# A change to a kernel

A Trainium2 kernel in Tile for eight cores. Each change is traced through the code before it is run; then its result is given, and at the end why.

## The inputs

From the reference program:

~~~python
D_MODEL = 1024
BATCH = 1
SEQ = 1024
DEPTH = 2
DN_HEADS = 8
DN_DK = 64
DN_DV = 64
DN_CONV = 5
DN_CHUNK = 64
ATTN_HEADS = 8
ATTN_KV_HEADS = 2
ATTN_GROUP = ATTN_HEADS // ATTN_KV_HEADS
ATTN_HD = 64
WINDOW = 128
ATTN_BLOCK = 128
ATTN_SPAN = ATTN_BLOCK + 2 * WINDOW
D_FF = 4 * D_MODEL
NORM_EPS = 1e-6
DN_QK = DN_HEADS * DN_DK
DN_V = DN_HEADS * DN_DV
DN_CONV_CH = 2 * DN_QK + DN_V
ATTN_Q = ATTN_HEADS * ATTN_HD
ATTN_KV = ATTN_KV_HEADS * ATTN_HD
IN_SPLITS = (DN_QK, DN_QK, DN_V, DN_V, 4 * DN_HEADS, ATTN_Q, ATTN_KV, ATTN_KV, 2 * D_MODEL)
IN_COLS = 2 * DN_QK + 2 * DN_V + 4 * DN_HEADS + ATTN_Q + 2 * ATTN_KV + 2 * D_MODEL
kernel_name = "hybrid_gdn_swa_bidir_encoder"
_first_inputs = setup_float32
_narrow_inputs = setup_float32
~~~

The reference program's inputs, by name, type and shape, before any split over the cores:

~~~text
x: bfloat16 [1, 1024, 1024]
w_in: bfloat16 [2, 1024, 4896]
conv_w: bfloat16 [2, 5, 1536]
a_log: bfloat16 [2, 2, 8]
dt_bias: bfloat16 [2, 2, 8]
dn_norm_w: bfloat16 [2, 64]
attn_sink: bfloat16 [2, 8]
w_up_a: bfloat16 [2, 512, 1024]
w_up_b: bfloat16 [2, 512, 1024]
w_out: bfloat16 [2, 1024, 1024]
norm_mix_pre: bfloat16 [2, 1024]
norm_mix_post: bfloat16 [2, 1024]
norm_mlp_pre: bfloat16 [2, 1024]
norm_mlp_post: bfloat16 [2, 1024]
w_mlp_in: bfloat16 [2, 1024, 4096]
w_mlp_out: bfloat16 [2, 4096, 1024]
~~~

## The kernel

This version passes the check below.

~~~python
import numpy as np
import ml_dtypes
import concourse.bass as bass
from concourse import mybir
BF = mybir.dt.bfloat16
F16 = mybir.dt.float16
F32 = mybir.dt.float32
ALU = mybir.AluOpType
ACT = mybir.ActivationFunctionType
AX = mybir.AxisListType
ALL = ("core_a", "core_b", "hbm")
EPS = 1e-6
NEG = -30000.0
GROUPS = [list(range(8))]
LEVELS = (1, 2, 4, 8, 16, 32, 64)
def input_shard_spec():
    return {
        "x": (None, ALL, None),
        "a_log": (None, None, ALL),
        "dt_bias": (None, None, ALL),
        "attn_sink": (None, ALL),
    }
def _consts():
    i = np.arange(128)
    cols = {}
    cols["ident"] = np.eye(128)
    cols["triF"] = (i[:, None] <= i[None]).astype(float)
    cols["triB"] = (i[:, None] >= i[None]).astype(float)
    cols["m1F"] = (i[:, None] > i[None]).astype(float)
    cols["m1B"] = (i[:, None] < i[None]).astype(float)
    cols["ones"] = np.ones((128, 128))
    st = np.zeros((128, 128))
    st[np.arange(128), np.arange(128) % 64] = 1.0
    cols["stack"] = st
    for b in LEVELS[:-1]:
        src = np.array([c for c in range(128) if (c // b) % 2 == 0])
        f = ((i[:, None] // (2 * b)) == (src[None] // (2 * b))) & ((i[:, None] // b) % 2 == 1)
        dst = np.array([c for c in range(128) if (c // b) % 2 == 1])
        g = ((i[:, None] // (2 * b)) == (dst[None] // (2 * b))) & ((i[:, None] // b) % 2 == 0)
        cols["lv%d" % b] = np.concatenate([f, g], axis=1).astype(float)
    names = list(cols)
    arr = np.concatenate([cols[n] for n in names], axis=1).astype(ml_dtypes.bfloat16)
    q = np.arange(128)[:, None]
    kk = np.arange(384)[None] - 128
    dist = np.abs(q - kk)
    bias = np.stack([np.where(dist <= 128, -(2.0 ** -(h + 1)) * dist, NEG) for h in range(8)])
    return names, arr, bias.astype(ml_dtypes.bfloat16)
def kernel(tc, ins, outs):
    nc = tc.nc
    names, carr, barr = _consts()
    pid = nc.sync.partition_id()
    cdram = nc.inline_tensor(carr, name="consts")
    bdram = nc.inline_tensor(barr, name="abias")
    V, S, P, T = nc.vector, nc.scalar, nc.gpsimd, nc.tensor
    ev = [0]
    def evac(out, in_):
        ev[0] += 1
        if ev[0] % 2:
            S.copy(out, in_)
        else:
            V.tensor_copy(out, in_)
    from contextlib import ExitStack
    es = ExitStack()
    with es:
        es.enter_context(nc.allow_non_contiguous_dma(reason="small strided parameter loads"))
        cp = es.enter_context(tc.sbuf_pool(name="const", bufs=1))
        ring = es.enter_context(tc.sbuf_pool(name="ring", bufs=7))
        wp = es.enter_context(tc.sbuf_pool(name="winp", bufs=1))
        pp = es.enter_context(tc.psum_pool(name="ps", bufs=2))
        def bank(tag, bufs, dt):
            return pp.tile([128, 512 if dt == F32 else 1024], dt, name=tag, tag=tag, bufs=bufs)
        sm = lambda dt=F32: bank("sm", 4, dt)
        at = lambda dt=F32: bank("at", 4, dt)
        x = cp.tile([128, 1024], F32, name="x")
        xb = cp.tile([128, 1024], BF, name="xb")
        nc.sync.dma_start(out=xb[:], in_=ins["x"][0])
        call = cp.tile([128, len(names) * 128], BF, name="call")
        nc.sync.dma_start(out=call[:, 0:128], in_=cdram[:, 0:128])
        C = {n: call[:, i * 128:(i + 1) * 128] for i, n in enumerate(names)}
        ident = C["ident"]
        ident16 = cp.tile([128, 128], F16, name="ident16")
        mhalf = cp.tile([128, 1], F32, name="mhalf")
        V.memset(mhalf[:], -0.5)
        phalf = cp.tile([128, 1], F32, name="phalf")
        V.memset(phalf[:], 0.5)
        fence = cp.tile([1, 8], F16, name="fence")
        fence2 = cp.tile([1, 8], F16, name="fence2")
        abias = cp.tile([128, 384], BF, name="abias")
        pfull = {}
        def cpow(out, in_, e=None):
            e = (mhalf if e is None else e)[:]
            while e.ndim < len(in_.shape):
                e = e.unsqueeze(2)
            return P.tensor_tensor(out, in_, e.to_broadcast(list(in_.shape)), ALU.pow)
        def wring(src, dims, pool=None):
            nm = "ringw" if pool is None else "ringx"
            t = (pool or ring).tile([128, 4096], BF, name=nm, tag=nm, **({} if pool is None else {"bufs": 6}))
            v = t[:].rearrange("p (k c) -> p k c", k=dims)
            if src is not None:
                nc.sync.dma_start(out=v, in_=src)
            return v
        for l in range(2):
            w_in = ins["w_in"][l].rearrange("(k p) c -> p k c", p=128)
            wA = wp.tile([128, 8, 128], BF, name="wA")
            wB = wp.tile([128, 8, 128], BF, name="wB")
            wC = wp.tile([128, 8, 128], BF, name="wC")
            wD = wp.tile([128, 8, 68], BF, name="wD")
            h64 = pid * 64
            g64 = (pid // 4) * 64
            wcf = {}
            def col(nm):
                t = wp.tile([128, 8], BF, name="c_" + nm)
                nc.sync.dma_start(out=t[:], in_=ins[nm][l].rearrange("(k p) -> p k", p=128))
                u = wp.tile([128, 8], F32, name="f_" + nm)
                V.tensor_copy(u[:], t[:])
                wcf[nm] = u
            col("norm_mix_pre")
            nc.sync.dma_start(out=wD[:, :, 0:64], in_=w_in[:, :, bass.ds(g64 + 2720, 64)])
            for a in range(4):
                nc.sync.dma_start(out=wD[:, :, 64 + a:65 + a], in_=w_in[:, :, bass.ds(pid + 2048 + a * 8, 1)])
            small = wp.tile([128, 8], BF, name="small")
            nc.sync.dma_start(out=small[:, 0:2], in_=ins["a_log"][l].rearrange("d o -> o d").to_broadcast([128, 2]))
            nc.sync.dma_start(out=small[:, 2:4], in_=ins["dt_bias"][l].rearrange("d o -> o d").to_broadcast([128, 2]))
            nc.sync.dma_start(out=small[:, 4:5], in_=ins["attn_sink"][l:l + 1, :].to_broadcast([128, 1]))
            nc.sync.dma_start(out=small[64:128, 5:6], in_=ins["dn_norm_w"][l].rearrange("(p o) -> p o", o=1))
            nc.sync.dma_start(out=wA[:, :, 0:64], in_=w_in[:, :, bass.ds(h64 + 512, 64)])
            nc.sync.dma_start(out=wA[:, :, 64:128], in_=w_in[:, :, bass.ds(h64 + 1024, 64)])
            cw = wp.tile([128, 2, 5], BF, name="cw")
            cwr = ins["conv_w"][l].rearrange("t c -> c t")
            nc.sync.dma_start(out=cw[0:64, 0, :], in_=cwr[bass.ds(h64 + 512, 64), :])
            nc.sync.dma_start(out=cw[64:128, 0, :], in_=cwr[bass.ds(h64 + 1024, 64), :])
            nc.sync.dma_start(out=cw[0:64, 1, :], in_=cwr[bass.ds(h64, 64), :])
            if l == 0:
                nc.sync.dma_start(out=call[:, 128:], in_=cdram[:, 128:])
            def loads_bc():
                nc.sync.dma_start(out=wC[:, :, 0:64], in_=w_in[:, :, bass.ds(h64 + 2080, 64)])
                nc.sync.dma_start(out=wC[:, :, 64:128], in_=w_in[:, :, bass.ds(g64 + 2592, 64)])
                nc.sync.dma_start(out=wB[:, :, 0:64], in_=w_in[:, :, bass.ds(h64, 64)])
                nc.sync.dma_start(out=wB[:, :, 64:128], in_=w_in[:, :, bass.ds(h64 + 1536, 64)])
                if l == 0:
                    nc.sync.dma_start(out=abias[:], in_=bdram[bass.ds(pid, 1)].rearrange("o p f -> (o p) f"))
                col("norm_mlp_pre")
            gate_loads = lambda: [wring(w_in[:, :, 2848 + n * 512:2848 + (n + 1) * 512], 8) for n in range(4)]
            if l == 1:
                loads_bc()
                wg = gate_loads()
            V.memset(cw[64:128, 1, :], 0.0)
            V.memset(cw[64:128, 1, 2:3], 1.0)
            par = wp.tile([128, 8], F32, name="par")
            V.tensor_copy(par[:, 0:5], small[:, 0:5])
            V.tensor_scalar(par[64:128, 5:6], small[64:128, 5:6], 0.5, None, ALU.mult)
            hT = wp.tile([128, 8, 128], F16, name="hT")
            send = wp.tile([128, 1024], F16, name="send")
            recv = wp.tile([128, 8, 128], F16, name="recv")
            tg = wp.tile([128, 16, 128], F16, name="tg")
            with ExitStack() as es2:
                dp = es2.enter_context(tc.sbuf_pool(name="dnx%d" % l, bufs=1, reuse_waits="tile"))
                ips = ExitStack()
                ip = ips.enter_context(tc.sbuf_pool(name="inp%d" % l, bufs=1))
                src = xb if l == 0 else x
                ss = ip.tile([128, 2], F32, name="ss")
                junk = ip.tile([128, 1024], BF, name="junk")
                for hf in range(2):
                    S.activation(junk[:, hf * 512:(hf + 1) * 512], src[:, hf * 512:(hf + 1) * 512], ACT.Square,
                                 scale=1.0 / 32, accum_out=ss[:, hf:hf + 1])
                st = ip.tile([128, 2], F32, name="st")
                V.tensor_scalar(st[:, 0:1], ss[:, 0:1], ss[:, 1:2], EPS, ALU.add, ALU.add)
                pw = cpow(st[:, 1:2], st[:, 0:1])
                if l == 0:
                    V.tensor_copy(ident16[:], ident)
                xs = ip.tile([128, 1024], F16, name="xs")
                V.tensor_scalar(xs[:, 0:640], src[:, 0:640], st[:, 1:2], None, ALU.mult)
                S.activation(xs[:, 640:1024], src[:, 640:1024], ACT.Copy, scale=st[:, 1:2])
                w = wcf["norm_mix_pre"]
                pv0, pv1 = sm(F16), sm(F16)
                pv0 = pv0[:].rearrange("p (k t) -> p k t", k=8)
                pv1 = pv1[:].rearrange("p (k t) -> p k t", k=8)
                for k in range(8):
                    T.transpose((pv0 if k < 5 else pv1)[:, k, :], xs[:, k * 128:(k + 1) * 128], ident16[:])
                V.tensor_tensor(hT[:, 0:5, :], pv0[:, 0:5, :], w[:, 0:5].unsqueeze(2).to_broadcast([128, 5, 128]), ALU.mult)
                for k in range(5, 8):
                    S.activation(hT[:, k, :], pv1[:, k, :], ACT.Copy, scale=w[:, k:k + 1])
                hall = ip.tile([128, 8, 1024], F16, name="hall")
                with tc.collective(replica_groups=GROUPS, shared_outs=[hall[:]], sems=1) as cc:
                    (r_,) = cc.sems
                    cc.remote_dma_broadcast_einops(
                        hall[:], hT[:].rearrange("p k t -> p (k t)"), remote_sem=r_, repeat="R p f -> S p R f")
                    cc.wait_inc(r_, 16, acquire=[hall[:]])
                hk = hall[:].rearrange("p r (k t) -> p r k t", k=8)
                fi = nc.sync.dma_start(out=fence[:], in_=hall[0:1, 0, 0:8])
                with tc.issue_after(fi.ins):
                    if l == 0:
                        loads_bc()
                        wg = gate_loads()
                    wu = {i: wring(ins[nm][l].rearrange("(k p) c -> p k c", p=128), 4) for i, nm in ((1, "w_up_b"), (0, "w_up_a"))}
                    nw = {}
                    for nm in ("norm_mix_post", "norm_mlp_post"):
                        t = wp.tile([128, 1024], BF, name="r_" + nm)
                        nc.sync.dma_start(out=t[:], in_=ins[nm][l:l + 1, :].to_broadcast([128, 1024]))
                        nw[nm] = t
                if l == 0:
                    for d in range(2):
                        for hf in range(2):
                            for b in LEVELS[:-1]:
                                t = cp.tile([128, 4, 128], F16, name="pf%d_%d_%d" % (d, hf, b))
                                with tc.issue_after(pw.ins):
                                    (V if hf else P).tensor_copy(t[:], ident16[:].unsqueeze(1).to_broadcast([128, 4, 128]))
                                pfull[d, hf, b] = t
                def gates():
                    for n in range(4):
                        ps = at()
                        for j in range(4):
                            for k in range(8):
                                T.matmul(ps[:, j * 128:(j + 1) * 128], lhsT=wg[n][:, k, j * 128:(j + 1) * 128], rhs=hT[:, k, :],
                                         start=k == 0, stop=k == 7)
                        S.activation(tg[:, n * 4:(n + 1) * 4, :].rearrange("p k t -> p (k t)"), ps[:], ACT.Tanh, scale=0.5)
                if l == 1:
                    gates()
                def proj(w, hf, pool=sm):
                    ps = pool()
                    for k in range(8):
                        T.matmul(ps[:], lhsT=w[:, k, :], rhs=hk[:, hf * 4:(hf + 1) * 4, k, :], start=k == 0, stop=k == 7)
                    return ps
                bc = lambda ap, n: ap.unsqueeze(2).to_broadcast([ap.shape[0], ap.shape[1], n])
                fl = lambda t: t[:].rearrange("p c f -> p (c f)")
                TI, TT = [], []
                for d in range(2):
                    for lst, nm in ((TI, "TI"), (TT, "TT")):
                        t = dp.tile([128, 8, 128], F16, name="%s%d" % (nm, d))
                        V.tensor_copy(t[:], ident16[:].unsqueeze(1).to_broadcast([128, 8, 128]))
                        lst.append(t)
                raw = [ip.tile([128, 1028], F16, name="raw%d" % a) for a in range(2)]
                diag = ip.tile([128, 2, 5, 128], BF, name="diag")
                for a in range(2):
                    with tc.issue_after(pw.ins):
                        P.tensor_tensor(diag[:, a], ident.unsqueeze(1).to_broadcast([128, 5, 128]),
                                        cw[:, a, :].unsqueeze(2).to_broadcast([128, 5, 128]), ALU.mult)
                    V.memset(raw[a][:, 0:2], 0.0)
                    V.memset(raw[a][:, 1026:1028], 0.0)
                vat = dp.tile([128, 8, 64], F16, name="vat")
                gat = dp.tile([128, 8, 4], F32, name="gat")
                for hf in range(2):
                    psd = sm()
                    pd = psd[:].rearrange("p (t c) -> p t c", t=4)
                    for t in range(4):
                        for k in range(8):
                            T.matmul(pd[:, t, 0:68], lhsT=hk[:, hf * 4 + t, k, :], rhs=wD[:, k, :], start=k == 0, stop=k == 7)
                    V.tensor_copy(gat[:, hf * 4:hf * 4 + 4, :], pd[:, :, 64:68])
                    S.copy(vat[:, hf * 4:hf * 4 + 4, :], pd[:, :, 0:64])
                f = lambda nm, dt=F32: dp.tile([128, 2, 8], dt, name=nm)
                gv = gat[:].rearrange("p t a -> p a t")
                zz, az = f("zz"), f("az")
                V.tensor_tensor(zz[:], gv[:, 0:2, :], par[:, 2:4].unsqueeze(2).to_broadcast([128, 2, 8]), ALU.add)
                V.scalar_tensor_tensor(az[:], zz[:], -1.0, zz[:], ALU.mult, ALU.min)
                e1, l1, eb, bet, sp = f("e1"), f("l1"), f("eb"), f("bet"), f("sp")
                S.activation(e1[:], az[:], ACT.Exp)
                S.activation(l1[:], e1[:], ACT.Ln, bias=1.0)
                V.scalar_tensor_tensor(sp[:], zz[:], 0.0, l1[:], ALU.max, ALU.add)
                ea = dp.tile([128, 2], F32, name="ea")
                S.activation(ea[:], par[:, 0:2], ACT.Exp)
                g = f("g")
                V.scalar_tensor_tensor(g[:], sp[:], -1.0, ea[:].unsqueeze(2).to_broadcast([128, 2, 8]), ALU.mult, ALU.mult)
                g16, gw = f("g16", F16), f("gw")
                V.tensor_scalar(g16[:], g[:], -400.0, None, ALU.max)
                V.tensor_copy(gw[:], g16[:])
                S.activation(eb[:], gv[:, 2:4, :], ACT.Exp, scale=-1.0)
                V.tensor_scalar(eb[:], eb[:], 1.0, 1e30, ALU.add, ALU.min)
                V.reciprocal(bet[:], eb[:])
                nbt = f("nbt")
                V.tensor_scalar(nbt[:], bet[:], -1.0, None, ALU.mult)
                mb = {}
                def make_mb(bs):
                    for b in bs:
                        for d in range(2):
                            m_ = dp.tile([128, 8, 64], F16, name="mb%d_%d" % (d, b))
                            P.tensor_tensor(m_[:], C["lv%d" % b][:, d * 64:d * 64 + 64].unsqueeze(1).to_broadcast([128, 8, 64]),
                                            bc(nbt[:, d, :], 64), ALU.mult)
                            mb[d, b] = m_
                make_mb((1, 2, 4, 8, 16, 32))
                def silu2(a, hf, out, pool=sm):
                    ps = pool()
                    for tp in range(5):
                        T.matmul(ps[:], lhsT=diag[:, a, tp, :], rhs=raw[a][:, hf * 512 + tp:hf * 512 + tp + 512],
                                 start=tp == 0, stop=tp == 4)
                    th = ip.tile([128, 512], F32, name="th", bufs=2)
                    S.activation(th[:], ps[:], ACT.Tanh, scale=0.5)
                    V.scalar_tensor_tensor(out, th[:], 1.0, ps[:], ALU.add, ALU.mult)
                sA = dp.tile([128, 1024], F16, name="sA")
                for hf in range(2):
                    ps = proj(wA, hf)
                    (V.tensor_copy if hf else S.copy)(raw[0][:, 2 + hf * 512:2 + (hf + 1) * 512], ps[:])
                DT, aT, NT, Qe, Kh, Rm, GL = [], [], [], [], [], [], []
                for d in range(2):
                    gl = dp.tile([128, 8, 128], F16, name="GL%d" % d, tag="GL%d" % d)
                    for c in range(8):
                        V.tensor_scalar(gl[:, c, :], C[("m1F", "m1B")[d]], gw[:, d, c:c + 1], None, ALU.mult)
                    GL.append(gl)
                psg = at()
                for d, tri in ((0, "triF"), (1, "triB")):
                    T.matmul(psg[:, d * 8:d * 8 + 8], lhsT=C[tri], rhs=g16[:, d, :], start=True, stop=True)
                T.matmul(psg[:, 16:32], lhsT=C["ones"], rhs=fl(g16), start=True, stop=True)
                gct = dp.tile([128, 32], F32, name="gct")
                V.tensor_copy(gct[:], psg[:, 0:32])
                dk_, egc, etot, ek, nbe = f("dk_"), f("egc"), f("etot"), f("ek"), f("nbe")
                V.tensor_tensor(fl(dk_), gct[:, 16:32], gct[:, 0:16], ALU.subtract)
                S.activation(fl(egc), gct[:, 0:16], ACT.Exp)
                S.activation(fl(etot), gct[:, 16:32], ACT.Exp)
                S.activation(fl(ek), fl(dk_), ACT.Exp)
                V.tensor_tensor(nbe[:], nbt[:], egc[:], ALU.mult)
                for hf in range(2):
                    silu2(0, hf, sA[:, hf * 512:(hf + 1) * 512])
                for d in range(2):
                    dt_ = dp.tile([128, 1024], F16, name="DT%d" % d)
                    for hf in range(2):
                        ps = sm()
                        for c in range(4):
                            T.matmul(ps[:, c * 128:(c + 1) * 128], lhsT=GL[d][:, hf * 4 + c, :], rhs=C[("triF", "triB")[d]], start=True, stop=True)
                        S.activation(dt_[:, hf * 512:(hf + 1) * 512], ps[:], ACT.Exp)
                    DT.append(dt_)
                KV = dp.tile([128, 8, 128], F16, name="KV")
                s4 = dp.tile([128, 8], F32, name="s4")
                rho2 = dp.tile([128, 8], F32, name="rho2")
                irho = dp.tile([128, 8], F32, name="irho")
                for d in range(2):
                    NT.append(dp.tile([128, 8, 128], F16, name="NT%d" % d))
                    aT.append(dp.tile([128, 1024], F16, name="aT%d" % d))
                def sumsq(src, hf, out, eps):
                    sq = dp.tile([64, 512], BF, name="sq", tag="sq", bufs=2)
                    sl = slice(hf * 512, (hf + 1) * 512)
                    V.tensor_tensor(sq[:], src[0:64, sl], src[0:64, sl], ALU.mult)
                    psn = sm()
                    for c in range(4):
                        T.matmul(psn[:, c:c + 1], lhsT=sq[:, c * 128:(c + 1) * 128], rhs=C["ones"][0:64, 0:1], start=True, stop=True)
                    V.tensor_scalar(out[:, hf * 4:hf * 4 + 4], psn[:, 0:4], eps, None, ALU.add)
                def gram(rhs, hf, outs_):
                    ps = sm()
                    for c in range(4):
                        sl = slice(hf * 512 + c * 128, hf * 512 + (c + 1) * 128)
                        T.matmul(ps[:, c * 128:(c + 1) * 128], lhsT=sA[0:64, sl], rhs=rhs[0:64, sl], start=True, stop=True)
                    gs = dp.tile([128, 512], F16, name="gs", tag="gs", bufs=2)
                    if hf == 0:
                        for c in range(4):
                            S.activation(gs[:, c * 128:(c + 1) * 128], ps[:, c * 128:(c + 1) * 128], ACT.Copy,
                                         scale=rho2[:, hf * 4 + c:hf * 4 + c + 1])
                    else:
                        V.tensor_tensor(gs[:].rearrange("p (c f) -> p c f", c=4), ps[:].rearrange("p (c f) -> p c f", c=4),
                                        bc(rho2[:, hf * 4:hf * 4 + 4], 128), ALU.mult)
                    hs = slice(hf * 512, (hf + 1) * 512)
                    for d in range(2):
                        V.tensor_tensor(outs_[d][:, hs], gs[:], DT[d][:, hs], ALU.mult)
                for hf in range(2):
                    h4 = slice(hf * 4, hf * 4 + 4)
                    sumsq(sA, hf, s4, 4 * EPS)
                    V.reciprocal(rho2[:, h4], s4[:, h4])
                    gram(sA, hf, [fl(NT[d]) for d in range(2)])
                aq = dp.tile([64, 1024], F16, name="aq")
                ak = dp.tile([64, 1024], F16, name="ak")
                qz = dp.tile([128, 1024], F16, name="qz")
                zs = qz[64:128, :]
                for hf in range(2):
                    ps = proj(wC, hf, at)
                    sl = slice(hf * 512, (hf + 1) * 512)
                    S.activation(aq[:, sl], ps[0:64, :], ACT.Copy, scale=0.125)
                    V.tensor_copy(ak[:, sl], ps[64:128, :])
                for hf in range(2):
                    psK = sm(F16)
                    for c in range(4):
                        T.transpose(psK[:, c * 128:(c + 1) * 128], sA[:, hf * 512 + c * 128:hf * 512 + (c + 1) * 128], ident16[:])
                    (S.copy if hf else V.tensor_copy)(KV[:, hf * 4:hf * 4 + 4, :].rearrange("p c f -> p (c f)"), psK[:, 0:512])
                def exchange(hs):
                    with tc.collective(replica_groups=GROUPS, shared_outs=[recv[hs]], sems=1) as cc:
                        (r_,) = cc.sems
                        cc.remote_dma_broadcast_einops(
                            recv[hs], send[hs].rearrange("p (s t) -> p s t", s=8), remote_sem=r_, rearrange="R p S t -> S p R t")
                        cc.wait_inc(r_, 16, acquire=[recv[hs]])
                negm = dp.tile([128, 8], F32, name="negm")
                sums = dp.tile([128, 8], F32, name="sums")
                esk = dp.tile([128, 8], F32, name="esk")
                psO = at()
                def att_tile(t):
                    b0, b1 = max(t - 1, 0), min(t + 1, 7)
                    n = (b1 - b0 + 1) * 128
                    bo = (b0 - (t - 1)) * 128
                    ps = at()
                    T.matmul(ps[:, 0:n], lhsT=aq[:, t * 128:(t + 1) * 128], rhs=ak[:, b0 * 128:b0 * 128 + n], start=True, stop=False)
                    T.matmul(ps[:, 0:n], lhsT=ident, rhs=abias[:, bo:bo + n], start=False, stop=True)
                    c1 = slice(t, t + 1)
                    mx = dp.tile([128, 1], F32, name="mx", bufs=2)
                    V.tensor_reduce(mx[:], ps[:, 0:n], AX.X, ALU.max)
                    V.tensor_scalar(negm[:, c1], mx[:], par[:, 4:5], -1.0, ALU.max, ALU.mult)
                    pr = dp.tile([128, 384], F16, name="pr", bufs=2)
                    S.activation(pr[:, 0:n], ps[:, 0:n], ACT.Exp, bias=negm[:, c1], accum_out=sums[:, c1])
                    pst = at(F16)
                    for j in range(n // 128):
                        T.transpose(pst[:, j * 128:(j + 1) * 128], pr[:, j * 128:(j + 1) * 128], ident16[:])
                    pT = dp.tile([128, 384], F16, name="pT", bufs=2)
                    evac(pT[:, 0:n], pst[:, 0:n])
                    for j in range(n // 128):
                        T.matmul(psO[:, t * 64:(t + 1) * 64], lhsT=pT[:, j * 128:(j + 1) * 128], rhs=vat[:, b0 + j, :],
                                 start=j == 0, stop=j == n // 128 - 1)
                def att_end():
                    ei = S.activation(esk[:], negm[:], ACT.Exp, bias=par[:, 4:5])
                    with tc.issue_after(ei.ins):
                        S.preload_act_table_set("sqrt_and_others")
                    V.tensor_tensor(sums[:], sums[:], esk[:], ALU.add)
                    rden = dp.tile([128, 8], F32, name="rden")
                    V.reciprocal(rden[:], sums[:])
                    ob = dp.tile([128, 8, 64], F16, name="ob")
                    V.tensor_tensor(ob[:], psO[:].rearrange("p (c f) -> p c f", c=8), bc(rden[:], 64), ALU.mult)
                    pst = at(F16)
                    for c in range(8):
                        T.transpose(pst[0:64, c * 128:(c + 1) * 128], ob[:, c, :], ident16[:])
                    S.copy(send[0:64, :], pst[0:64, :])
                chains = [(d, hf) for hf in range(2) for d in range(2)]
                def halfcols(ap, b, odd):
                    return ap.rearrange("p c (m two b) -> p c m two b", two=2, b=b)[:, :, :, odd, :]
                def hc1(ap, b, odd):
                    return ap.rearrange("p (m two b) -> p m two b", two=2, b=b)[:, :, odd, :]
                for b in LEVELS[:-1]:
                    for d, hf in chains:
                        cs = slice(hf * 4, hf * 4 + 4)
                        ps = sm()
                        for c in range(4):
                            rhs = hc1(ident16[:], b, d) if b == 1 else hc1(TI[d][:, hf * 4 + c, :], b, d)
                            T.matmul(ps[:, c * 64:(c + 1) * 64], lhsT=NT[d][:, hf * 4 + c, :], rhs=rhs, start=True, stop=True)
                        pfi = V.tensor_tensor(halfcols(pfull[d, hf, b][:], b, d), ps[:, 0:256].rearrange("p (c m b) -> p c m b", c=4, b=b),
                                        mb[d, b][:, cs, :].rearrange("p c (m b) -> p c m b", b=b), ALU.mult)
                    for d, hf in chains:
                        pf = pfull[d, hf, b]
                        ps = sm()
                        for c in range(4):
                            o = ps[:, 256 + c * 64:256 + (c + 1) * 64]
                            tt = ident16[:] if b == 1 else TT[d][:, hf * 4 + c, :]
                            T.matmul(o, lhsT=pf[:, c, :], rhs=hc1(tt, b, 1 - d), start=True, stop=True)
                        if b < 32:
                            for c in range(4):
                                o = ps[:, c * 64:(c + 1) * 64]
                                ti = ident16[:] if b == 1 else TI[d][:, hf * 4 + c, :]
                                tt = ident16[:] if b == 1 else TT[d][:, hf * 4 + c, :]
                                T.matmul(o, lhsT=ident16[:], rhs=hc1(ti, b, d), start=True, stop=False)
                                T.matmul(o, lhsT=tt, rhs=hc1(pf[:, c, :], b, d), start=False, stop=True)
                        rr = lambda ap: ap.rearrange("p (c m b) -> p c m b", c=4, b=b)
                        cs = slice(hf * 4, hf * 4 + 4)
                        S.copy(halfcols(TT[d][:, cs, :], b, 1 - d), rr(ps[:, 256:512]))
                        if b < 32:
                            (V.tensor_copy if (d, hf) == (1, 1) else S.copy)(halfcols(TI[d][:, cs, :], b, d), rr(ps[:, 0:256]))
                    if b == 2:
                        with tc.issue_after(pfi.ins):
                            cpow(irho[:], s4[:], phalf)
                            for d in range(2):
                                V.tensor_tensor(DT[d][:].rearrange("p (c f) -> p c f", c=8), DT[d][:].rearrange("p (c f) -> p c f", c=8),
                                                C[("triF", "triB")[d]].unsqueeze(1).to_broadcast([128, 8, 128]), ALU.mult)
                            bv = dp.tile([128, 2, 8], F32, name="bv")
                            ek2 = dp.tile([128, 2, 8], F32, name="ek2")
                            for d in range(2):
                                V.scalar_tensor_tensor(bv[:, d, :], bet[:, d, :], 0.5, irho[:], ALU.mult, ALU.mult)
                                V.tensor_tensor(ek2[:, d, :], ek[:, d, :], rho2[:], ALU.mult)
                        for hf in range(2):
                            ps = proj(wB, hf, at)
                            S.copy(raw[1][:, 2 + hf * 512:2 + (hf + 1) * 512], ps[:])
                        for hf in range(2):
                            silu2(1, hf, qz[:, hf * 512:(hf + 1) * 512], at)
                        V.tensor_scalar(zs, zs, par[64:128, 5:6], None, ALU.mult)
                        ips.close()
                        lp = es2.enter_context(tc.sbuf_pool(name="dnl%d" % l, bufs=1, reuse_waits="tile"))
                    for t in {2: (0,), 4: (1, 2), 8: (3,), 16: (4, 5), 32: (6,)}.get(b, ()):
                        att_tile(t)
                IE = lp.tile([128, 8, 64], F32, name="IE")
                psQ = sm(F16)
                for c in range(8):
                    T.transpose(psQ[:, c * 64:(c + 1) * 64], qz[0:64, c * 128:(c + 1) * 128], ident16[0:64, 0:64])
                qtok = lp.tile([128, 8, 64], F16, name="qtok")
                S.copy(fl(qtok), psQ[:, 0:512])
                for d in range(2):
                    R_ = lp.tile([128, 8, 128], F16, name="R%d" % d)
                    P.tensor_tensor(R_[:, :, 0:64], KV[:, :, 64:128], bc(bv[:, d, :], 64), ALU.mult)
                    P.tensor_tensor(R_[:, :, 64:128], KV[:, :, 0:64], bc(nbe[:, d, :], 64), ALU.mult)
                    Rm.append(R_)
                    Kh.append(lp.tile([128, 8, 64], F16, name="Kh%d" % d))
                    Qe.append(lp.tile([128, 8, 64], F16, name="Qe%d" % d))
                for d in range(2):
                    hs = slice(d * 64, d * 64 + 64)
                    P.tensor_tensor(Kh[d][:], KV[:, :, 0:64], bc(ek2[:, d, :], 64), ALU.mult)
                    P.tensor_tensor(IE[hs], C["stack"][hs, 0:64].unsqueeze(1).to_broadcast([64, 8, 64]),
                                    bc(etot[hs, d, :], 64), ALU.mult)
                for d in range(2):
                    P.tensor_tensor(Qe[d][:], qtok[:], bc(egc[:, d, :], 64), ALU.mult)
                Xs = [lp.tile([128, 8, 128], F16, name="X%d" % d) for d in range(2)]
                Y = [lp.tile([128, 8, 128], F16, name="Y%d" % d) for d in range(2)]
                half = lambda d, far: slice(64, 128) if (d == 0) == far else slice(0, 64)
                for d, hf in chains:
                    nr, cs = half(d, False), slice(hf * 4, hf * 4 + 4)
                    ps = sm()
                    for c in range(4):
                        T.matmul(ps[nr, c * 128:(c + 1) * 128], lhsT=TT[d][nr, hf * 4 + c, nr], rhs=Rm[d][nr, hf * 4 + c, :], start=True, stop=True)
                    (S.copy if d == 0 else V.tensor_copy)(Xs[d][nr, cs, :].rearrange("p c f -> p (c f)"), ps[nr, :])
                for d, hf in chains:
                    nr, fr, cs = half(d, False), half(d, True), slice(hf * 4, hf * 4 + 4)
                    ps = sm()
                    for c in range(4):
                        T.matmul(ps[fr, c * 128:(c + 1) * 128], lhsT=NT[d][nr, hf * 4 + c, fr], rhs=Xs[d][nr, hf * 4 + c, :], start=True, stop=True)
                    if d == 0 and hf == 0:
                        for c in range(4):
                            S.activation(Y[d][fr, c, :], ps[fr, c * 128:(c + 1) * 128], ACT.Copy, scale=nbt[fr, d, c:c + 1])
                    else:
                        V.tensor_tensor(Y[d][fr, cs, :], ps[fr, :].rearrange("p (c f) -> p c f", c=4), bc(nbt[fr, d, cs], 128), ALU.mult)
                for d, hf in chains:
                    fr, cs = half(d, True), slice(hf * 4, hf * 4 + 4)
                    ps = sm()
                    for c in range(4):
                        o = ps[fr, c * 128:(c + 1) * 128]
                        T.matmul(o, lhsT=TT[d][fr, hf * 4 + c, fr], rhs=Rm[d][fr, hf * 4 + c, :], start=True, stop=False)
                        T.matmul(o, lhsT=TT[d][fr, hf * 4 + c, fr], rhs=Y[d][fr, hf * 4 + c, :], start=False, stop=True)
                    (V.tensor_copy if d == 1 and hf == 1 else S.copy)(Xs[d][fr, cs, :].rearrange("p c f -> p (c f)"), ps[fr, :])
                psa = sm()
                for d in range(2):
                    for c in range(8):
                        T.matmul(psa[d * 64:d * 64 + 64, c * 64:(c + 1) * 64], lhsT=Xs[d][:, c, 64:128], rhs=Kh[d][:, c, :],
                                 start=True, stop=True)
                AT = lp.tile([128, 8, 64], F16, name="AT")
                V.tensor_tensor(fl(AT), psa[:], fl(IE), ALU.add)
                St = lp.tile([128, 8, 64], F16, name="St")
                V.memset(St[0:64, 0, :], 0.0)
                V.memset(St[64:128, 7, :], 0.0)
                if l == 0:
                    gates()
                att_tile(7)
                psb = sm()
                for s in range(7):
                    for d in range(2):
                        c = s if d == 0 else 7 - s
                        T.matmul(psb[d * 64:d * 64 + 64, s * 64:s * 64 + 64], lhsT=Kh[d][:, c, :], rhs=Xs[d][:, c, 0:64], start=True, stop=True)
                Bs = lp.tile([128, 7, 64], F32, name="Bs")
                V.tensor_copy(fl(Bs), psb[:, 0:448])
                for s in range(7):
                    for d in range(2):
                        c = s if d == 0 else 7 - s
                        nxt = c + 1 if d == 0 else c - 1
                        hs = slice(d * 64, d * 64 + 64)
                        if s == 0:
                            V.tensor_copy(St[hs, nxt, :], Bs[hs, 0, :])
                        else:
                            ps = at()
                            T.matmul(ps[hs, 0:64], lhsT=AT[hs, c, :], rhs=St[hs, c, :], start=True, stop=True)
                            V.tensor_tensor(St[hs, nxt, :], ps[hs, 0:64], Bs[hs, s, :], ALU.add)
                att_end()
                exchange(slice(0, 64))
                for hf in range(2):
                    gram(qz, hf, [t[:] for t in aT])
                eq = dp.tile([128, 8], F32, name="eq")
                for hf in range(2):
                    sumsq(qz, hf, eq, 4 * EPS)
                V.tensor_scalar(eq[:], eq[:], 64.0 * EPS, None, ALU.mult)
                QT = lp.tile([128, 1024], F16, name="QT")
                for hf in range(2):
                    ps = sm()
                    for d in range(2):
                        for c in range(4):
                            o = ps[d * 64:d * 64 + 64, c * 128:(c + 1) * 128]
                            cc_ = hf * 4 + c
                            T.matmul(o, lhsT=Qe[d][:, cc_, :], rhs=ident16[:], start=True, stop=False)
                            T.matmul(o, lhsT=Xs[d][:, cc_, 64:128], rhs=aT[d][:, cc_ * 128:(cc_ + 1) * 128], start=False, stop=True)
                    evac(QT[:, hf * 512:(hf + 1) * 512], ps[:])
                stk = [wp.tile([128, 4, 128], F16, name="stk%d" % i) for i in range(2)]
                def stack(i):
                    rv = recv[64:128] if i == 0 else recv[0:64]
                    rv = rv.rearrange("p (j two) t -> p j two t", two=2)
                    for w_ in range(2):
                        V.tensor_copy(stk[i][w_ * 64:w_ * 64 + 64], rv[:, :, w_, :])
                def up(i, n):
                    ps = at()
                    for j in range(4):
                        for r in range(4):
                            T.matmul(ps[:, j * 128:(j + 1) * 128], lhsT=wu[i][:, r, n * 512 + j * 128:n * 512 + (j + 1) * 128],
                                     rhs=stk[i][:, r, :], start=r == 0, stop=r == 3)
                    tv = tg[:, i * 8 + n * 4:i * 8 + n * 4 + 4, :].rearrange("p k t -> p (k t)")
                    V.scalar_tensor_tensor(tv, tv, 1.0, ps[:], ALU.add, ALU.mult)
                stack(1)
                up(1, 0)
                up(1, 1)
                pso = sm()
                for c in range(8):
                    o = pso[:, c * 64:(c + 1) * 64]
                    sl = slice(c * 128, (c + 1) * 128)
                    T.matmul(o, lhsT=aT[0][:, sl], rhs=Xs[0][:, c, 0:64], start=True, stop=False)
                    T.matmul(o, lhsT=aT[1][:, sl], rhs=Xs[1][:, c, 0:64], start=False, stop=False)
                    T.matmul(o, lhsT=QT[:, sl], rhs=St[:, c, :], start=False, stop=True)
                osq = lp.tile([128, 8, 64], BF, name="osq")
                S.activation(fl(osq), pso[:], ACT.Square, scale=0.125)
                oss = lp.tile([128, 2, 8], F32, name="oss")
                V.tensor_reduce(oss[:, 0, :], osq[:], AX.X, ALU.add)
                V.tensor_tensor(oss[:, 0, :], oss[:, 0, :], eq[:], ALU.add)
                S.activation(oss[:, 1, :], oss[:, 0, :], ACT.Sqrt)
                V.reciprocal(oss[:, 1, :], oss[:, 1, :])
                on = lp.tile([128, 8, 64], F16, name="on")
                V.tensor_tensor(on[:], pso[:].rearrange("p (c f) -> p c f", c=8), bc(oss[:, 1, :], 64), ALU.mult)
                pst = sm(F16)
                for c in range(8):
                    T.transpose(pst[64:128, c * 128:(c + 1) * 128], on[:, c, :], ident16[:])
                V.tensor_tensor(send[64:128, :], pst[64:128, :], zs, ALU.mult)
                exchange(slice(64, 128))
            with tc.sbuf_pool(name="tok%d" % l, bufs=1) as tp:
                f2 = nc.sync.dma_start(out=fence2[:], in_=recv[64:65, 0, 0:8])
                wmi = ins["w_mlp_in"][l].rearrange("(k p) c -> p k c", p=128)
                mT = tp.tile([128, 8, 128], F16, name="mT")
                stack(0)
                for n in range(2):
                    up(0, n)
                    k4 = slice(n * 4, n * 4 + 4)
                    V.tensor_tensor(mT[:, k4, :], tg[:, k4, :], tg[:, 8 + n * 4:12 + n * 4, :], ALU.add)
                psm = [at(), at()]
                for n in range(2):
                    wo = wring(ins["w_out"][l].rearrange("(k p) c -> p k c", p=128)[:, :, n * 512:(n + 1) * 512], 8)
                    for k in range(8):
                        T.matmul(psm[n][:], lhsT=mT[:, k, :], rhs=wo[:, k, :], start=k == 0, stop=k == 7)
                def postnorm(psx, wrow, eps, want_bf, want_f):
                    junk = tp.tile([128, 1024], BF, name="junk")
                    ss = tp.tile([128, 2], F32, name="ss2")
                    for hf in range(2):
                        S.activation(junk[:, hf * 512:(hf + 1) * 512], psx[hf][:], ACT.Square, scale=1.0 / 32, accum_out=ss[:, hf:hf + 1])
                    st = tp.tile([128, 2], F32, name="sst")
                    V.tensor_scalar(st[:, 0:1], ss[:, 0:1], ss[:, 1:2], eps, ALU.add, ALU.add)
                    cpow(st[:, 1:2], st[:, 0:1])
                    y = tp.tile([128, 1024], F32, name="ynorm")
                    for hf in range(2):
                        sl = slice(hf * 512, (hf + 1) * 512)
                        V.scalar_tensor_tensor(y[:, sl], psx[hf][:], st[:, 1:2], wrow[:, sl], ALU.mult, ALU.mult)
                        if want_bf:
                            V.tensor_tensor(xb[:, sl], x[:, sl], y[:, sl], ALU.add)
                        elif want_f:
                            V.tensor_tensor(x[:, sl], x[:, sl], y[:, sl], ALU.add)
                    if want_bf and want_f:
                        for hf in range(2):
                            sl = slice(hf * 512, (hf + 1) * 512)
                            P.tensor_tensor(x[:, sl], x[:, sl], y[:, sl], ALU.add)
                if l == 0:
                    V.tensor_copy(x[:], xb[:])
                postnorm(psm, nw["norm_mix_post"], 4 * EPS, True, True)
                h2 = tp.tile([128, 8, 128], BF, name="h2")
                w = wcf["norm_mlp_pre"]
                for hf in range(2):
                    ps = sm(BF)
                    pv = ps[:, 0:512].rearrange("p (k t) -> p k t", k=4)
                    for k in range(4):
                        T.transpose(pv[:, k, :], xb[:, (hf * 4 + k) * 128:(hf * 4 + k + 1) * 128], ident)
                    k0 = hf * 4
                    if hf:
                        V.tensor_tensor(h2[:, k0:k0 + 4, :], pv[:, 0:4, :], w[:, k0:k0 + 4].unsqueeze(2).to_broadcast([128, 4, 128]), ALU.mult)
                    else:
                        for k in range(4):
                            S.activation(h2[:, k, :], pv[:, k, :], ACT.Copy, scale=w[:, k:k + 1])
                junk = tp.tile([128, 1024], BF, name="junk")
                mx = tp.tile([128, 4], F32, name="mxs")
                S.activation(junk[:], x[:], ACT.Square, scale=1.0 / 32, accum_out=mx[:, 0:1])
                V.tensor_scalar(mx[:, 1:2], mx[:, 0:1], EPS, None, ALU.add)
                V.tensor_tensor(mx[:, 2:3], mx[:, 1:2], mx[:, 1:2], ALU.mult)
                V.tensor_scalar(mx[:, 3:4], mx[:, 2:3], EPS, None, ALU.mult)
                psy = [at(), at()]
                for n in range(8):
                    second = tp if n in (2, 4, 6) else None
                    with tc.issue_after(f2.ins) if second else ExitStack():
                        wi = wring(wmi[:, :, n * 512:(n + 1) * 512], 8, second)
                        wo = wring(ins["w_mlp_out"][l][n * 512:(n + 1) * 512].rearrange("(k p) c -> p k c", p=128), 4, second)
                    ps = sm()
                    for j in range(4):
                        for k in range(8):
                            T.matmul(ps[:, j * 128:(j + 1) * 128], lhsT=wi[:, k, j * 128:(j + 1) * 128], rhs=h2[:, k, :],
                                     start=k == 0, stop=k == 7)
                    ur = tp.tile([128, 512], BF, name="ur", bufs=2)
                    uT = tp.tile([128, 4, 128], BF, name="uT", bufs=2)
                    for hf in range(2):
                        sl = slice(hf * 256, hf * 256 + 256)
                        S.activation(ur[:, sl], ps[:, sl], ACT.Relu)
                        V.tensor_tensor(fl(uT)[:, sl], ur[:, sl], ps[:, sl], ALU.mult)
                    for j in range(4):
                        for hf in range(2):
                            T.matmul(psy[hf][:], lhsT=uT[:, j, :], rhs=wo[:, j, hf * 512:(hf + 1) * 512],
                                     start=n == 0 and j == 0, stop=n == 7 and j == 3)
                postnorm(psy, nw["norm_mlp_post"], mx[:, 3:4], l == 1, l == 0)
        with tc.sbuf_pool(name="fin", bufs=1) as fp:
            xall = fp.tile([128, 8, 1024], BF, name="xall")
            with tc.collective(replica_groups=GROUPS, shared_outs=[xall[:]], sems=1) as cc:
                (r_,) = cc.sems
                cc.remote_dma_broadcast_einops(xall[:], xb[:], remote_sem=r_, repeat="R p f -> S p R f")
                cc.wait_inc(r_, 16, acquire=[xall[:]])
            nc.sync.dma_start(out=outs[0][0].rearrange("(r p) d -> p r d", p=128), in_=xall[:])
~~~

## The check

Each version is built for the chip and then run in the instruction-level simulator with its race detector on. The run must end, and the outputs must be finite and agree with the reference within bounds. A version can fail by a data race, a semaphore race, a deadlock, NaN or inf, wrong values, a read of memory that it has not written, or a refusal by the build. The simulator fills memory that was never written with NaN and refuses most reads of bytes that still belong to an earlier tile. Tile gives a tile its slot at its first write; tiles of one tag take their slots in the order in which the code first writes them, while other ready work may be reordered; a deadlock over slots is found when the kernel is built. The race detector takes semaphore waits and drains, with what follows from them, as order. Queue order serves between TensorE's matmuls and transposes, except in the row-tile case below; on another engine it does not order a compute instruction's write after an earlier compute instruction's read, whatever the distance. It also counts as data races, when nothing orders them, two engines on one PSUM bank and 32-partition quadrant, reads included; two matmuls from different row tiles of one tiling mode into one bank and quadrant; and two Pool instructions in which different Q7 cores both read or both write the same 16 partitions, the cores being counted from each operand's start partition. A wait on an engine's compute instruction covers its earlier compute instructions. Most reads of SBUF or PSUM bytes last written under another tensor's name are refused, padding included.

## Change 1, to the kernel above

~~~diff
--- before.py
+++ after.py
@@ -201,7 +201,7 @@
                 if l == 0:
                     for d in range(2):
                         for hf in range(2):
-                            for b in LEVELS[:-1]:
+                            for b in LEVELS[1:-1]:
                                 t = cp.tile([128, 4, 128], F16, name="pf%d_%d_%d" % (d, hf, b))
                                 with tc.issue_after(pw.ins):
                                     (V if hf else P).tensor_copy(t[:], ident16[:].unsqueeze(1).to_broadcast([128, 4, 128]))
@@ -332,7 +332,7 @@
                     for c in range(4):
                         T.matmul(psn[:, c:c + 1], lhsT=sq[:, c * 128:(c + 1) * 128], rhs=C["ones"][0:64, 0:1], start=True, stop=True)
                     V.tensor_scalar(out[:, hf * 4:hf * 4 + 4], psn[:, 0:4], eps, None, ALU.add)
-                def gram(rhs, hf, outs_):
+                def gram(rhs, hf, outs_, eng=V):
                     ps = sm()
                     for c in range(4):
                         sl = slice(hf * 512 + c * 128, hf * 512 + (c + 1) * 128)
@@ -347,7 +347,7 @@
                                         bc(rho2[:, hf * 4:hf * 4 + 4], 128), ALU.mult)
                     hs = slice(hf * 512, (hf + 1) * 512)
                     for d in range(2):
-                        V.tensor_tensor(outs_[d][:, hs], gs[:], DT[d][:, hs], ALU.mult)
+                        eng.tensor_tensor(outs_[d][:, hs], gs[:], DT[d][:, hs], ALU.mult)
                 for hf in range(2):
                     h4 = slice(hf * 4, hf * 4 + 4)
                     sumsq(sA, hf, s4, 4 * EPS)
@@ -423,26 +423,26 @@
                         for c in range(4):
                             rhs = hc1(ident16[:], b, d) if b == 1 else hc1(TI[d][:, hf * 4 + c, :], b, d)
                             T.matmul(ps[:, c * 64:(c + 1) * 64], lhsT=NT[d][:, hf * 4 + c, :], rhs=rhs, start=True, stop=True)
-                        pfi = V.tensor_tensor(halfcols(pfull[d, hf, b][:], b, d), ps[:, 0:256].rearrange("p (c m b) -> p c m b", c=4, b=b),
+                        pfi = V.tensor_tensor(halfcols(TI[d][:, cs, :] if b == 1 else pfull[d, hf, b][:], b, d), ps[:, 0:256].rearrange("p (c m b) -> p c m b", c=4, b=b),
                                         mb[d, b][:, cs, :].rearrange("p c (m b) -> p c m b", b=b), ALU.mult)
                     for d, hf in chains:
-                        pf = pfull[d, hf, b]
+                        pf = TI[d][:, hf * 4:hf * 4 + 4, :] if b == 1 else pfull[d, hf, b]
                         ps = sm()
                         for c in range(4):
                             o = ps[:, 256 + c * 64:256 + (c + 1) * 64]
                             tt = ident16[:] if b == 1 else TT[d][:, hf * 4 + c, :]
                             T.matmul(o, lhsT=pf[:, c, :], rhs=hc1(tt, b, 1 - d), start=True, stop=True)
-                        if b < 32:
+                        if 1 < b < 32:
                             for c in range(4):
                                 o = ps[:, c * 64:(c + 1) * 64]
-                                ti = ident16[:] if b == 1 else TI[d][:, hf * 4 + c, :]
-                                tt = ident16[:] if b == 1 else TT[d][:, hf * 4 + c, :]
+                                ti = TI[d][:, hf * 4 + c, :]
+                                tt = TT[d][:, hf * 4 + c, :]
                                 T.matmul(o, lhsT=ident16[:], rhs=hc1(ti, b, d), start=True, stop=False)
                                 T.matmul(o, lhsT=tt, rhs=hc1(pf[:, c, :], b, d), start=False, stop=True)
                         rr = lambda ap: ap.rearrange("p (c m b) -> p c m b", c=4, b=b)
                         cs = slice(hf * 4, hf * 4 + 4)
                         S.copy(halfcols(TT[d][:, cs, :], b, 1 - d), rr(ps[:, 256:512]))
-                        if b < 32:
+                        if 1 < b < 32:
                             (V.tensor_copy if (d, hf) == (1, 1) else S.copy)(halfcols(TI[d][:, cs, :], b, d), rr(ps[:, 0:256]))
                     if b == 2:
                         with tc.issue_after(pfi.ins):
@@ -520,8 +520,6 @@
                 AT = lp.tile([128, 8, 64], F16, name="AT")
                 V.tensor_tensor(fl(AT), psa[:], fl(IE), ALU.add)
                 St = lp.tile([128, 8, 64], F16, name="St")
-                V.memset(St[0:64, 0, :], 0.0)
-                V.memset(St[64:128, 7, :], 0.0)
                 if l == 0:
                     gates()
                 att_tile(7)
@@ -531,22 +529,19 @@
                         c = s if d == 0 else 7 - s
                         T.matmul(psb[d * 64:d * 64 + 64, s * 64:s * 64 + 64], lhsT=Kh[d][:, c, :], rhs=Xs[d][:, c, 0:64], start=True, stop=True)
                 Bs = lp.tile([128, 7, 64], F32, name="Bs")
+                V.tensor_copy(St[:, 1, :], psb[:, 0:64])
                 V.tensor_copy(fl(Bs), psb[:, 0:448])
-                for s in range(7):
+                psr = at()
+                for s in range(1, 7):
+                    o = psr[:, s * 64:s * 64 + 64]
                     for d in range(2):
-                        c = s if d == 0 else 7 - s
-                        nxt = c + 1 if d == 0 else c - 1
                         hs = slice(d * 64, d * 64 + 64)
-                        if s == 0:
-                            V.tensor_copy(St[hs, nxt, :], Bs[hs, 0, :])
-                        else:
-                            ps = at()
-                            T.matmul(ps[hs, 0:64], lhsT=AT[hs, c, :], rhs=St[hs, c, :], start=True, stop=True)
-                            V.tensor_tensor(St[hs, nxt, :], ps[hs, 0:64], Bs[hs, s, :], ALU.add)
+                        T.matmul(o[hs], lhsT=AT[hs, s if d == 0 else 7 - s, :], rhs=St[hs, s, :], start=True, stop=True)
+                    V.tensor_tensor(St[:, s + 1, :], o, Bs[:, s, :], ALU.add)
                 att_end()
                 exchange(slice(0, 64))
                 for hf in range(2):
-                    gram(qz, hf, [t[:] for t in aT])
+                    gram(qz, hf, [t[:] for t in aT], P)
                 eq = dp.tile([128, 8], F32, name="eq")
                 for hf in range(2):
                     sumsq(qz, hf, eq, 4 * EPS)
@@ -584,7 +579,10 @@
                     sl = slice(c * 128, (c + 1) * 128)
                     T.matmul(o, lhsT=aT[0][:, sl], rhs=Xs[0][:, c, 0:64], start=True, stop=False)
                     T.matmul(o, lhsT=aT[1][:, sl], rhs=Xs[1][:, c, 0:64], start=False, stop=False)
-                    T.matmul(o, lhsT=QT[:, sl], rhs=St[:, c, :], start=False, stop=True)
+                    if c > 0:
+                        T.matmul(o, lhsT=QT[0:64, sl], rhs=St[0:64, c, :], start=False, stop=c == 7)
+                    if c < 7:
+                        T.matmul(o, lhsT=QT[64:128, sl], rhs=St[64:128, 7 - c, :], start=False, stop=True)
                 osq = lp.tile([128, 8, 64], BF, name="osq")
                 S.activation(fl(osq), pso[:], ACT.Square, scale=0.125)
                 oss = lp.tile([128, 2, 8], F32, name="oss")
~~~

### Trace

1. The hunks, in order.
 - The `pfull` set-up starts at `LEVELS[1:-1]`, so the tiles `pfd_hf_1` no longer exist.
 - `gram` takes `eng=V`; the last multiply runs on `eng`.
 - The level loop at b=1 writes the product into `TI[d]` and takes `pf` from `TI[d]`. The `TI` matmuls and copy are now under `1 < b < 32`.
 - The two `St` memsets are gone.
 - The scan indexes `St` by step s in both halves, one `at()` bank `psr` serves all steps, and one Vector add covers both halves.
 - The second `gram` pair passes `P`.
 - In `pso`, one K=128 `QT` matmul becomes two K=64 matmuls, rows 0:64 and 64:128.

2. Names. Is `pfull[d, hf, 1]` still looked up? Both uses are guarded: `TI[d][:, cs, :] if b == 1 else pfull[...]` and `pf = TI[d][...] if b == 1`. Python evaluates only the chosen arm, so there is no KeyError. `cs` is set at the top of the first inner loop. `pfi` at b=2 is still the Vector multiply into `pfull`. Space shrinks by four tiles.

3. `gram` on Pool. The operands are `outs_[d]` = `aT[d]`, `gs` and `DT[d]`, all F16 in SBUF and starting at partition 0. Pool may not touch PSUM, and none of these is PSUM; the PSUM reads of `ps` stay on S and V. All three operands span 128 partitions, so within this multiply each Q7 core works on its own 16 and no two cores meet. Tile puts the waits for `gs` (bufs=2) and for the later TensorE reads of `aT`. Legal.

4. Level 1 by value, d=0, hf=0. `TI[0]` begins as identity, from `V.tensor_copy(t[:], ident16[:]...)`. The first matmul uses `hc1(ident16[:], 1, 0)`, the even columns, with no read of `TI`. The Vector write then replaces the even columns of `TI[0]` by `ps * mb[0,1]`. `mb[0,1]` comes from `lv1`'s first 64 columns: `((i // 2) == (src // 2)) & (i % 2 == 1)` with src even. For src=0 the mask is 1 at row 1 only; row 0, the diagonal, is 0. Columns 0, 2, 4, ... of `TI` now hold X alone, with no 1 on the diagonal.

5. Does anything put the diagonal back? Before the change, the column became `ident16ᵀ·hc1(ident16) + ident16ᵀ·hc1(pf)` = I + X, copied to `TI`. Now both the matmuls and the copy are skipped at b=1, so column 0 stays X. The use as `pf` is right: `pfᵀ·TT` on odd columns gives the identity rows plus Xᵀ in the even rows, as it did with `pfull`, whose even columns were X too. So `TT` after level 1 is right and `TI` is not.

6. Following that to level 2, d=0: `rhs = hc1(TI[0][:, c, :], 2, 0)` is columns 0, 1, 4, 5, ... For column 0 the product `NTᵀ·TI[:,0]` should include N's direct entries at column 0 (rows 2, 3) and now holds only the term through row 1. `mb[0,2]` keeps rows 2 and 3, so `pfull[0,0,2]` is wrong there, and `TT` takes it over at `S.copy(halfcols(TT...))`. d=1 is the mirror: odd columns lose their diagonal. Every later level and `Xs` use this. The values are finite and materially wrong: direct couplings of half the tokens are dropped. That is a fault of values, visible only at the final comparison.

7. Scan, s=1: `T.matmul(o[0:64], lhsT=AT[0:64, 1, :], rhs=St[0:64, 1, :])` and `T.matmul(o[64:128], lhsT=AT[64:128, 6, :], rhs=St[64:128, 1, :])`. They are two row tiles in one bank. Do they share a quadrant? The first writes quadrants 0 and 1, the second 2 and 3, so no. Vector then reads columns 64:128 of `psr` and writes `St[:, 2, :]`. At s=2 both matmuls read `St[.., 2, :]`, so they wait for that add; Vector's read of the bank is over before TensorE writes again. At s=6 it writes slot 7, the last. Every group is a single `start=True` matmul, so clearing the bank's bits harms nothing already written. Closed by the `St` dependence.

8. Unwritten `St`. Slot 0 is never written now. `V.tensor_copy(St[:, 1, :], psb[:, 0:64])` fills slot 1 in all 128 partitions, and s=1..6 fill 2..7. The reads in `pso` are `St[0:64, c]` for c=1..7 and, for c=0..6, `St[64:128, 7 - c]`, slots 7 down to 1. Slot 0 is never read. `psb` columns 0:64 are written in both halves at s=0. For the backward half, chunk c's incoming state comes after step 7-c-1, which is slot 7-c. Indexing agrees. Flags: c=0 stops on the upper matmul, c=7 on the lower, so each group ends.

9. `at` slots: `psO` lives until `att_end`; `psr` takes one slot; `att_end` takes one more. Four exist, and previously each step from s=1 took its own for each direction. No cycle appears.

10. `pso`, c=1. After two K=128 matmuls come
 `T.matmul(o, lhsT=QT[0:64, sl], rhs=St[0:64, 1, :], start=False, stop=False)` and
 `T.matmul(o, lhsT=QT[64:128, sl], rhs=St[64:128, 6, :], start=False, stop=True)`.
 Operands start at partition 0 and partition 64 with K=64, so the row tiles are (0) and (64) of one 64-row mode. M is 128: both write all four quadrants, and the same columns 64:128 of the same bank.

11. Is there an order between these two? They sit back to back in TensorE's queue with no wait on any other engine's work: `St` slots 1 and 6 were both finished long before, and Tile gives two TensorE instructions queue order only. The Trainium skill's PSUM page states that different row tiles may not access the same bank at the same time, and that software must synchronise them; two writes from different row tiles of one mode into one bank × quadrant were measured to raise the collision error or give silently wrong sums. The check names this pair as a data race. It recurs for c=1 through 6; c=0 and c=7 have only one of the two. Step 7's pair escaped by quadrant; this one does not.

12. Do earlier lines already have such a pair? The third `Xs` loop has two K=64 matmuls into one `o`, but both use rows `fr`, the same row tile. The `QT` loop uses K=128. The pattern is new.

13. Weighing. Two faults were found. The row-tile race in `pso` is in layer 0, on every core, and follows from the printed order alone on any schedule; the race detector meets it during the run. The lost diagonal of `TI` would make the output wrong, but shows only when outputs are compared, after the run ends. The forecast is a data race at the two `QT`/`St` matmuls, with wrong values behind it.

Verdict before the run: it fails with a data race (chance of passing: 3 in 100).

### Result

The version failed with a data race.

~~~text
concourse.bass_interp.WorkerRaceCondition: Worker process crashed during simulation: 1 (exit code 1), 2 (exit code 1), 3 (exit code 1), 4 (exit code 1), 5 (exit code 1), 6 (exit code 1), 7 (exit code 1), 8 (exit code 1)
Worker 1 raised bass_rust.PsumBankConflict: PSUM bank conflict (core 0): PE WRITE(sm_1652) and the earlier PE WRITE(sm_1652) both use PSUM bank 1, partitions 0-31, and nothing orders them: the earlier instruction is PE instruction #1728 and engine PE is only synchronized with PE instructions through #1726. PSUM collision: two Tensor Engine matmuls from different row tiles (stationary operands at SBUF partitions 64 and 0, tiling mode 64x128) write the same PSUM bank quadrant (partitions 0-127 and 0-127) without ordering. The PE array runs different row tiles of one tiling mode concurrently; on  [cut]
Prior Instruction I-1655 :  PE Matmult wait:S[DVE_88]>=165 out=[dt.float32@sm_1652_set:[[512, 128], [1, 64]]] in=[dt.float16@St_1326_set+33216:[[512, 64], [1, 64]], dt.float16@QT_1575_set+65536:[[1024, 64], [1, 128]]] start_tensor_calc=False stop_tensor_calc=True tile_size=(64, 128) tile_position=(64, 0) ldweights=False  layer=timed_kernel
Current Instruction I-1658 :  PE Matmult out=[dt.float32@sm_1652_set+64:[[512, 128], [1, 64]]] in=[dt.float16@St_1326_set+64:[[512, 64], [1, 64]], dt.float16@QT_1575_set+128:[[1024, 64], [1, 128]]] start_tensor_calc=False stop_tensor_calc=False tile_size=(64, 128) tile_position=(0, 0) ldweights=False  layer=timed_kernel
Prior Instruction Traceback:
File "kernel.py", line 585, in kernel
T.matmul(o, lhsT=QT[64:128, sl], rhs=St[64:128, 7 - c, :], start=False, stop=True)
~~~

## Trying a fix

Step 11's row-tile race: #1728 (I-1655), chunk 0's upper `QT`/`St` matmul, meets I-1658, chunk 1's lower one, in `sm_1652`, bank 1; PE is synchronized only through #1726. The text is cut. K=128 needs chunk-ordered states. Step 5's missing diagonal needs adding too.

~~~diff
--- before.py
+++ after.py
@@ -426,4 +426,7 @@
                         pfi = V.tensor_tensor(halfcols(TI[d][:, cs, :] if b == 1 else pfull[d, hf, b][:], b, d), ps[:, 0:256].rearrange("p (c m b) -> p c m b", c=4, b=b),
                                         mb[d, b][:, cs, :].rearrange("p c (m b) -> p c m b", b=b), ALU.mult)
+                        if b == 1:
+                            tic = halfcols(TI[d][:, cs, :], b, d)
+                            V.tensor_tensor(tic, tic, hc1(ident16[:], b, d).unsqueeze(1).to_broadcast([128, 4, 64, 1]), ALU.add)
                     for d, hf in chains:
                         pf = TI[d][:, hf * 4:hf * 4 + 4, :] if b == 1 else pfull[d, hf, b]
@@ -539,4 +542,10 @@
                         T.matmul(o[hs], lhsT=AT[hs, s if d == 0 else 7 - s, :], rhs=St[hs, s, :], start=True, stop=True)
                     V.tensor_tensor(St[:, s + 1, :], o, Bs[:, s, :], ALU.add)
+                Sc = lp.tile([128, 8, 64], F16, name="Sc")
+                V.memset(Sc[0:64, 0, :], 0.0)
+                V.memset(Sc[64:128, 7, :], 0.0)
+                V.tensor_copy(Sc[0:64, 1:8, :], St[0:64, 1:8, :])
+                for c in range(7):
+                    S.copy(Sc[64:128, c, :], St[64:128, 7 - c, :])
                 att_end()
                 exchange(slice(0, 64))
@@ -580,8 +589,5 @@
                     T.matmul(o, lhsT=aT[0][:, sl], rhs=Xs[0][:, c, 0:64], start=True, stop=False)
                     T.matmul(o, lhsT=aT[1][:, sl], rhs=Xs[1][:, c, 0:64], start=False, stop=False)
-                    if c > 0:
-                        T.matmul(o, lhsT=QT[0:64, sl], rhs=St[0:64, c, :], start=False, stop=c == 7)
-                    if c < 7:
-                        T.matmul(o, lhsT=QT[64:128, sl], rhs=St[64:128, 7 - c, :], start=False, stop=True)
+                    T.matmul(o, lhsT=QT[:, sl], rhs=Sc[:, c, :], start=False, stop=True)
                 osq = lp.tile([128, 8, 64], BF, name="osq")
                 S.activation(fl(osq), pso[:], ACT.Square, scale=0.125)
~~~

Every `pso` matmul now has K=128, so no two row tiles meet there. `Sc` is written in all eight slots of both halves and costs 1 KiB per partition, against 4 KiB freed by the removed `pfull` tiles. Adding identity makes the chosen `TI` columns I + X and leaves the `TT` product unchanged, since the added ones lie in rows it does not select. The remaining risks are the broadcast's form and an unseen value fault. Chance of passing: 87 in 100.

The patched version passed the check.

The run confirms that the patched version passes; it was not run on a chip. The patch cures the row-tile race at its source and keeps the scan indexed by step with one add per step. It gives up the split `QT` pair and the saving of the two memsets, and adds, in each layer, eight copies into `Sc` and four level-1 adds. Both repairs ran together, so neither the race's cure nor the diagonal's need was tested alone.

## Why change 1 failed

The Trainium skill's PSUM page, like the message, gives the rule: software must order TensorE writes from different row tiles of one tiling mode into one bank and quadrant. Which columns of the bank each matmul writes does not matter: the reported pair writes columns 0:64 and 64:128. Before the change, the single K=128 `QT` matmul used the full height, so no second row tile existed.

The hazard is real on a chip: that page records error 1004 at 4 or more fp32 columns, and these have 64.

The trace in hindsight. Steps 10 and 11 decided it and hold on the rule: two row tiles, M=128, one bank, queue order only. Step 11 understates the reach. It counts pairs inside one iteration, c=1 through 6, which is six. The reported pair crosses from c=0's upper matmul to c=1's lower one, with two K=128 matmuls between; seven such crossings exist.

The result agrees with step 7: the scan's pair in `psr` drew no report before this one, and the patched version passes with both row tiles in that bank, on separate quadrants. It also keeps `gram` on `P`, which settles step 3 for the check.

The lost diagonal of `TI` in steps 4 to 6 follows from the code, but no run reached the value comparison with it. The patched version adds the identity back and met that comparison.

To carry over. When a K=128 accumulating matmul is split into two K=64 ones on partitions 0:64 and 64:128, check whether both halves write the same PSUM bank and quadrants. Look across loop iterations too, since other columns or full-height matmuls in between give no order that the race detector counts.
